# A change to a kernel

A Trainium2 kernel in Tile for eight cores. Each change is traced through the code before it is run; then its result is given, and at the end why.

## The reference

~~~python
import math
import jax, jax.numpy as jnp
from jax import lax
import numpy as np
D_MODEL = 2048
BATCH = 1
SEQ = 256
DEPTH = 2
N_A_LAYERS = DEPTH // 2
N_B_LAYERS = DEPTH - N_A_LAYERS
CONV_WIDTH = 31
HEAD_DIM = 128
N_HEADS = D_MODEL // HEAD_DIM
N_KV_HEADS = 4
GROUP = N_HEADS // N_KV_HEADS
WINDOWS = (128, 512, 2048)
DILATIONS = (1, 4, 16)
BLOCK = 128
PAD_UNIT = math.lcm(*DILATIONS) * BLOCK
ROPE_THETA = 500000.0
ROT_DIM = HEAD_DIM // 4
D_FF = 4 * D_MODEL
NORM_EPS = 1e-6
LN_EPS = 1e-5
kernel_name = "yoco_conformer_dilated_hybrid"
def rmsnorm(x, g):
    x32 = x.astype(jnp.float32)
    y = x32 * lax.rsqrt(jnp.mean(x32 * x32, axis=-1, keepdims=True) + NORM_EPS)
    return (y * g.astype(jnp.float32)).astype(x.dtype)
def layernorm(x, g, b):
    x32 = x.astype(jnp.float32)
    mu = jnp.mean(x32, axis=-1, keepdims=True)
    xc = x32 - mu
    var = jnp.mean(xc * xc, axis=-1, keepdims=True)
    y = xc * lax.rsqrt(var + LN_EPS) * g.astype(jnp.float32) + b.astype(jnp.float32)
    return y.astype(x.dtype)
def rope_tables(seq):
    pos = jnp.arange(seq, dtype=jnp.float32)
    inv = ROPE_THETA ** (-jnp.arange(0, ROT_DIM, 2, dtype=jnp.float32) / ROT_DIM)
    ang = pos[:, None] * inv[None, :]
    return jnp.cos(ang), jnp.sin(ang)
def partial_rope(x, cos, sin):
    half = ROT_DIM // 2
    shape = (1, x.shape[1]) + (1,) * (x.ndim - 3) + (half,)
    c = cos.reshape(shape).astype(x.dtype)
    s = sin.reshape(shape).astype(x.dtype)
    x1 = x[..., :half]
    x2 = x[..., half:ROT_DIM]
    return jnp.concatenate([x1 * c - x2 * s, x2 * c + x1 * s, x[..., ROT_DIM:]], axis=-1)
def conformer_conv(y, w_in, b_in, w_dw, b_dw, ln_g, ln_b, w_out, b_out):
    u = y @ w_in + b_in
    a, gate = jnp.split(u, 2, axis=-1)
    u = a * jax.nn.sigmoid(gate)
    u = lax.conv_general_dilated(
        u, w_dw[:, None, :], window_strides=(1,), padding=[(CONV_WIDTH - 1, 0)],
        dimension_numbers=("NWC", "WIO", "NWC"), feature_group_count=u.shape[-1]) + b_dw
    u = jax.nn.silu(layernorm(u, ln_g, ln_b))
    return u @ w_out + b_out
def sq_relu_mlp(y, w_in, w_out):
    h = jax.nn.relu(y @ w_in)
    return (h * h) @ w_out
def shared_kv(h, g, w_kv, cos, sin):
    B, S, _ = h.shape
    kv = rmsnorm(h, g) @ w_kv
    k, v = jnp.split(kv, 2, axis=-1)
    k = partial_rope(k.reshape(B, S, N_KV_HEADS, HEAD_DIM), cos, sin)
    v = v.reshape(B, S, N_KV_HEADS, HEAD_DIM)
    return k, v
def _with_prev_block(t):
    prev = jnp.pad(t[:, :-1], ((0, 0), (1, 0)) + ((0, 0),) * (t.ndim - 2))
    return jnp.concatenate([prev, t], axis=2)
def dilated_branch(q, k, v, dil, steps):
    B, Sp, KVH, G, hd = q.shape
    n = Sp // dil // BLOCK
    qb = q.reshape(B, n, BLOCK, dil, KVH, G, hd)
    kw = _with_prev_block(k.reshape(B, n, BLOCK, dil, KVH, hd))
    vw = _with_prev_block(v.reshape(B, n, BLOCK, dil, KVH, hd))
    s = jnp.einsum("bncrhgd,bnkrhd->bnrhgck", qb, kw,
                   preferred_element_type=jnp.float32) * (1.0 / math.sqrt(hd))
    c = jnp.arange(BLOCK)[:, None]
    j = jnp.arange(2 * BLOCK)[None, :]
    dist = c + BLOCK - j
    band = (dist >= 0) & (dist <= steps)
    first = (jnp.arange(n) == 0)[:, None, None]
    valid = band[None] & ~(first & (j < BLOCK)[None])
    s = jnp.where(valid[None, :, None, None, None], s, -jnp.inf)
    m = jnp.max(s, axis=-1, keepdims=True)
    p = jnp.exp(s - m)
    l = jnp.sum(p, axis=-1, keepdims=True)
    o = jnp.einsum("bnrhgck,bnkrhd->bncrhgd", p.astype(v.dtype), vw)
    l_t = jnp.transpose(l[..., 0], (0, 1, 5, 2, 3, 4))
    lse = jnp.transpose((m + jnp.log(l))[..., 0], (0, 1, 5, 2, 3, 4))
    o = o.astype(jnp.float32) / l_t[..., None]
    return o.reshape(B, Sp, KVH, G, hd), lse.reshape(B, Sp, KVH, G)
def dilated_mixture(q, k, v):
    S = q.shape[1]
    Sp = -(-S // PAD_UNIT) * PAD_UNIT
    pad = Sp - S
    q = jnp.pad(q, ((0, 0), (0, pad), (0, 0), (0, 0), (0, 0)))
    k = jnp.pad(k, ((0, 0), (0, pad), (0, 0), (0, 0)))
    v = jnp.pad(v, ((0, 0), (0, pad), (0, 0), (0, 0)))
    outs, lses = [], []
    for win, dil in zip(WINDOWS, DILATIONS):
        o, lse = dilated_branch(q, k, v, dil, win // dil)
        outs.append(o)
        lses.append(lse)
    w = jax.nn.softmax(jnp.stack(lses, axis=0), axis=0)
    o = jnp.einsum("ibshg,ibshgd->bshgd", w, jnp.stack(outs, axis=0))
    return o[:, :S].astype(q.dtype)
def dilated_attn_layer(y, k, v, w_q, w_o, cos, sin):
    B, S, _ = y.shape
    q = partial_rope((y @ w_q).reshape(B, S, N_KV_HEADS, GROUP, HEAD_DIM), cos, sin)
    o = dilated_mixture(q, k, v)
    return o.reshape(B, S, N_HEADS * HEAD_DIM) @ w_o
def setup_float32(seed: int = 0) -> dict:
    key = jax.random.key(0)
    ks = jax.random.split(key, 20)
    D = D_MODEL
    f32 = jnp.float32
    def nrm(k, shape, scale):
        return jax.random.normal(k, shape, f32) * scale
    return {
        "x": nrm(ks[0], (BATCH, SEQ, D), 1.0),
        "norm_mix": 1.0 + nrm(ks[1], (DEPTH, D), 0.01),
        "norm_mlp": 1.0 + nrm(ks[2], (DEPTH, D), 0.01),
        "conv_w_in": nrm(ks[3], (N_A_LAYERS, D, 2 * D), D ** -0.5),
        "conv_b_in": nrm(ks[4], (N_A_LAYERS, 2 * D), 0.02),
        "conv_w_dw": nrm(ks[5], (N_A_LAYERS, CONV_WIDTH, D), CONV_WIDTH ** -0.5),
        "conv_b_dw": nrm(ks[6], (N_A_LAYERS, D), 0.02),
        "conv_ln_g": 1.0 + nrm(ks[7], (N_A_LAYERS, D), 0.01),
        "conv_ln_b": nrm(ks[8], (N_A_LAYERS, D), 0.02),
        "conv_w_out": nrm(ks[9], (N_A_LAYERS, D, D), D ** -0.5),
        "conv_b_out": nrm(ks[10], (N_A_LAYERS, D), 0.02),
        "kv_norm": 1.0 + nrm(ks[11], (D,), 0.01),
        "w_kv": nrm(ks[12], (D, 2 * N_KV_HEADS * HEAD_DIM), D ** -0.5),
        "attn_w_q": nrm(ks[13], (N_B_LAYERS, D, N_HEADS * HEAD_DIM), D ** -0.5),
        "attn_w_o": nrm(ks[14], (N_B_LAYERS, N_HEADS * HEAD_DIM, D), (N_HEADS * HEAD_DIM) ** -0.5),
        "mlp_w_in": nrm(ks[15], (DEPTH, D, D_FF), D ** -0.5),
        "mlp_w_out": nrm(ks[16], (DEPTH, D_FF, D), D_FF ** -0.5),
        "final_norm": 1.0 + nrm(ks[17], (D,), 0.01),
    }
def reference_float32(x, norm_mix, norm_mlp, conv_w_in, conv_b_in, conv_w_dw, conv_b_dw,
              conv_ln_g, conv_ln_b, conv_w_out, conv_b_out, kv_norm, w_kv,
              attn_w_q, attn_w_o, mlp_w_in, mlp_w_out, final_norm):
    S = x.shape[1]
    cos, sin = rope_tables(S)
    h = x
    k_sh = None
    v_sh = None
    for layer in range(DEPTH):
        y = rmsnorm(h, norm_mix[layer])
        if layer < N_A_LAYERS:
            a = layer
            h = h + conformer_conv(y, conv_w_in[a], conv_b_in[a], conv_w_dw[a], conv_b_dw[a],
                                   conv_ln_g[a], conv_ln_b[a], conv_w_out[a], conv_b_out[a])
        else:
            j = layer - N_A_LAYERS
            h = h + dilated_attn_layer(y, k_sh, v_sh, attn_w_q[j], attn_w_o[j], cos, sin)
        h = h + sq_relu_mlp(rmsnorm(h, norm_mlp[layer]), mlp_w_in[layer], mlp_w_out[layer])
        if layer == N_A_LAYERS - 1:
            k_sh, v_sh = shared_kv(h, kv_norm, w_kv, cos, sin)
    return rmsnorm(h, final_norm)
_drawn_inputs = setup_float32
def setup_float32(seed=0):
    import zlib
    import numpy as np
    out = dict(_drawn_inputs(seed))
    spreads = {}
    factors = {'norm_mix': 8.0,
     'norm_mlp': 5.094,
     'conv_b_in': 4.06,
     'conv_ln_g': 7.894,
     'conv_ln_b': 4.591,
     'conv_b_out': 2.69,
     'kv_norm': 34.566,
     'final_norm': 32.13,
     'conv_b_dw': 4.216}
    for name, (base, spread) in spreads.items():
        noise = np.random.default_rng([zlib.crc32(name.encode()), seed]).standard_normal(out[name].shape)
        drawn = base * np.exp(spread * noise) if base else spread * noise
        out[name] = __import__('jax').numpy.asarray(drawn.astype(out[name].dtype))
    for name, factor in factors.items():
        out[name] = (out[name] * factor).astype(out[name].dtype)
    return out
def setup_inputs():
    return {k: jnp.asarray(v).astype(jnp.bfloat16) for k, v in setup_float32(0).items()}
def reference(**inputs):
    out = reference_float32(**{k: v.astype(jnp.float32) for k, v in inputs.items()})
    return jax.tree.map(lambda v: v.astype(jnp.bfloat16), out)
~~~

## The kernel

This version passes the check below. Parts that the changes do not touch are left out, as marked.

~~~python
import math
import numpy as np
import concourse.bass as bass
from concourse import mybir
BF = mybir.dt.bfloat16
F16 = mybir.dt.float16
F32 = mybir.dt.float32
I32 = mybir.dt.int32
ACT = mybir.ActivationFunctionType
OP = mybir.AluOpType
AX = mybir.AxisListType
ALL = ("core_a", "core_b", "hbm")
# ... lines 13 to 61 left out
def kernel(tc, ins, outs):
# ... lines 63 to 68 left out
    with ExitStack() as st:
# ... lines 70 to 78 left out
        def load(dst, src_):
            i = nc.sync.dma_start(out=dst, in_=src_)
# ... lines 81 to 86 left out
        early = mp.tile([128, 16384], BF, name="mw", tag="mw")
        xs = [early[:, 2048 * h: 2048 * h + 2048] for h in range(2)]
        xT = early[:, 4096:8192].bitcast(F16).rearrange("p (k t) -> p k t", k=16)
# ... lines 90 to 97 left out
        src = ins["conv_w_in"][0, :, :].rearrange("(k p) (two r c) -> p k two r c", p=128, two=2, r=8)
        for q in range(4):
            for two in (1, 0):
                load(wci[:, 4 * q: 4 * q + 4, two, :], src[:, 4 * q: 4 * q + 4, two, bass.ds(pid, 1), :])
# ... lines 102 to 132 left out
        blank = early[:, 12288:12800]
        nc.vector.memset(blank, 0.0)
        warm_bank = pt.tile([128, 512], F32, name="warm", tag="ptr")
        def warm(n, cols=512):
            for _ in range(n):
# ... lines 138 to 156 left out
        nc.gpsimd.dma_start(
            out=colsB[0:4, :],
            in_=ins["conv_b_in"][0, :].rearrange("(two r t p) -> r two t p", two=2, r=8, p=128)[bass.ds(pid, 1), :, :, :])
# ... lines 160 to 183 left out
        art = [[recv([128, 2, 8, 64], f"ar{h}{t}") for t in range(2)] for h in range(2)]
        ar = [[art[h][c // 2][:, c % 2, :, :] for c in range(4)] for h in range(2)]
        orr = [[art[h][t][:].rearrange("p c r f -> p (c r f)").rearrange("p (r a) -> p r a", r=8) for t in range(2)] for h in range(2)]
        sr = [[recv([128, 8, 4 if i == 0 else 3 if (h, i) == (1, 4) else 2], f"sr{h}_{i}", F32) for i in range(5)] for h in range(2)]
# ... lines 188 to 191 left out
        def allgather(dst, src_):
            s = cc.sems[nsem[0]]
            nsem[0] += 1
            inc = cc.remote_dma_broadcast_einops(dst, src_, remote_sem=s, repeat="R p a -> S p R a")
            cc.wait_inc(s, inc, acquire=[dst])
        def allgather2(dst, src_, dst2, src2):
            s = cc.sems[nsem[0]]
            nsem[0] += 1
            inc = cc.remote_dma_broadcast_einops(dst, src_, remote_sem=s, repeat="R p a -> S p R a")
            inc += cc.remote_dma_broadcast_einops(dst2, src2, remote_sem=s, repeat="R p a -> S p R a")
            cc.wait_inc(s, inc, acquire=[dst, dst2])
        def alltoall(dst, src_):
            s = cc.sems[nsem[0]]
            nsem[0] += 1
            inc = cc.remote_dma_broadcast_einops(dst, src_, remote_sem=s, rearrange="R p S f -> S p R f")
            cc.wait_inc(s, inc, acquire=[dst])
# ... lines 208 to 226 left out
        scale = [None, None]
        def set_scale(h, n16):
            s = cp.tile([128, 2], F32, name=f"scale{h}", tag=f"scale{h}", bufs=3)
            nc.vector.tensor_scalar(out=s[:, 0:1], in0=n16[:], scalar1=0.0625, scalar2=1.0, op0=OP.mult, op1=OP.min)
            nc.vector.reciprocal(out=s[:, 1:2], in_=s[:, 0:1])
            scale[h] = s
        def row_of(col):
            p = pt.tile([128, 128], F32, name="prow", tag="ptr")
            mm(p[:], col.broadcast_to([128, 128]), idf[:], True, True)
            r = kp.tile([128, 128], F32, name="rowb", bufs=3)
            nc.scalar.activation(out=r[:], in_=p[:], func=ACT.Copy)
            return r
        def cols_of(raw, n, name):
            p = pt.tile([128, n], BF, name="pcol", tag="ptr")
            nc.tensor.transpose(p[:], raw[:], idb[0:n, 0:n])
            c = cp.tile([128, n], F32, name=name)
            nc.vector.tensor_copy(out=c[:], in_=p[:])
            return c
        gx = cols_of(colsA, 16, "gx")
        dwc = cp.tile([128, 4, 16], BF, name="dwc")
        diag = wp.tile([128, 4, 16, 64], BF, name="diag", tag="diag")
        def diags(g, e):
            e.tensor_tensor(out=diag[:, g, :, :], in0=pair[:].unsqueeze(1).broadcast_to([128, 16, 64]),
                            in1=dwc[:, g, :].unsqueeze(2).broadcast_to([128, 16, 64]), op=OP.mult)
        def transpose_x(h, k):
            p = pt.tile([128, 4, 128], BF, name="ptx", tag="ptr")
            for j in range(4):
                nc.tensor.transpose(p[:, j, :], xs[h][:, 128 * (k + j): 128 * (k + j) + 128], idb[:])
            return lambda whole=False: evacuate_x(h, k, p, whole)
        def evacuate_x(h, k, p, whole=False):
            if whole:
                nc.vector.tensor_tensor(out=xT[:, k: k + 4, 128 * h: 128 * h + 128], in0=p[:],
                                        in1=gx[:, k: k + 4].unsqueeze(2).broadcast_to([128, 4, 128]), op=OP.mult)
                return
            for j in range(4):
                dst, col = xT[:, k + j, 128 * h: 128 * h + 128], gx[:, k + j: k + j + 1]
                if k % 8:
                    nc.scalar.activation(out=dst, in_=p[:, j, :], func=ACT.Copy, scale=col)
                else:
                    nc.vector.tensor_scalar(out=dst, in0=p[:, j, :], scalar1=col, scalar2=None, op0=OP.mult)
# ... lines 267 to 276 stand in the diff
            nc.vector.scalar_tensor_tensor(out=w[:], in0=ssx[:, 0:1], scalar=-1.0, in1=ssx[:, 1:2], op0=OP.mult, op1=OP.subtract)
            yield
            nc.vector.tensor_scalar(out=w[:], in0=w[:], scalar1=EPS, scalar2=None, op0=OP.subtract)
            yield
            y = kp.tile([128, 1], F32, name="nwt")
            t = kp.tile([128, 1], F32, name="nwt2")
            nc.vector.tensor_scalar(out=y[:].bitcast(I32), in0=w[:].bitcast(I32), scalar1=-0.5,
                                    scalar2=float(0x5F3759DF - 2 ** 30), op0=OP.mult, op1=OP.add)
            yield
            for c in (3.0, 12.0):
                nc.vector.scalar_tensor_tensor(out=t[:], in0=w[:], scalar=y[:], in1=y[:], op0=OP.mult, op1=OP.mult)
                yield
                nc.vector.scalar_tensor_tensor(out=y[:], in0=t[:], scalar=c, in1=y[:], op0=OP.add, op1=OP.mult)
                yield
            rxs[h] = kp.tile([128, 1], F32, name="ratio")
            nc.vector.tensor_scalar(out=rxs[h][:], in0=y[:], scalar1=0.0625, scalar2=None, op0=OP.mult)
            yield
            set_scale(h, y)
            yield
        KORD = list(range(0, 16, 2)) + list(range(1, 16, 2))
        SC = 1.0 / math.sqrt(128.0)
        kvT = cp.tile([128, 2, 2, 128], F16, name="kvT")
        vv = cp.tile([128, 2, 128], F16, name="vv")
        def ktile(buf, k):
            return buf[k % 2][:, k // 2, :]
        def glu(h, t, pa, pg, row):
            g = kp.tile([128, 128], F32, name="gl", tag="gl", bufs=6)
            nc.vector.tensor_tensor(out=g[:], in0=pg, in1=row[:], op=OP.mult)
            nc.scalar.activation(out=g[:], in_=g[:], func=ACT.Sigmoid, bias=cb[:, 2 + t: 3 + t])
            a = kp.tile([128, 128], F32, name="al", tag="gl", bufs=6)
            nc.vector.tensor_tensor(out=a[:], in0=pa, in1=row[:], op=OP.mult)
            def fin():
                for q in range(2):
                    own, far = slice(64 * q, 64 * q + 64), slice(64 - 64 * q, 128 - 64 * q)
                    s0 = 32 + 128 * h
                    nc.vector.scalar_tensor_tensor(out=u[own, 2 * t + q, s0 - q: s0 - q + 128], in0=a[own, :], scalar=cb[own, t: t + 1],
                                                   in1=g[own, :], op0=OP.add, op1=OP.mult)
                    nc.scalar.activation(out=u[far, 2 * t + q, s0 - 1 + q: s0 + 127 + q], in_=u[own, 2 * t + q, s0 - q: s0 - q + 128],
                                         func=ACT.Copy)
            return fin
        def norm_scale(h, t):
            y = kp.tile([128, 128], F16, name="y16", bufs=3)
            nc.vector.tensor_scalar(out=y[:], in0=res[h][:, 128 * t: 128 * t + 128], scalar1=scale[h][:, 0:1], scalar2=None, op0=OP.mult)
            return y
        def norm_pay(y, t, gain):
            q = pt.tile([128, 128], F16, name="ptr", tag="ptr")
            nc.tensor.transpose(q[:], y[:], idh[:])
            pay = kp.tile([128, 128], F16, name="pay", tag="pay", bufs=4)
            if gain is None:
                nc.vector.tensor_copy(out=pay[:], in_=q[:])
            else:
                nc.vector.tensor_scalar(out=pay[:], in0=q[:], scalar1=gain[:, t: t + 1], scalar2=None, op0=OP.mult)
            return pay
        def square_sum(h, t, ss):
            sq = kp.tile([128, 128], F32, name="sq", tag="gl", bufs=6)
            nc.scalar.activation(out=sq[:], in_=res[h][:, 128 * t: 128 * t + 128], func=ACT.Square, accum_out=ss[:, t: t + 1])
        def norm_ratio(h, i, between=None, first=None):
            tot = kp.tile([128, 1], F32, name="tot")
            nc.vector.tensor_reduce(out=tot[:], in_=sr[h][i][:, :, 0:2], axis=AX.XY, op=OP.add)
            n16 = rms16(tot[:], between)
            rc = kp.tile([128, 1], F32, name="ratio")
            nc.vector.tensor_scalar(out=rc[:], in0=n16[:], scalar1=scale[h][:, 1:2], scalar2=0.0625, op0=OP.mult, op1=OP.mult)
            first and first(rc)
            set_scale(h, n16)
            return rc
        def bank():
# ... lines 343 to 349 stand in the diff
                for _ in x_rstd_steps(0, ssx):
                    pass
                rx = rxs[0]
                yield
                pu = [bank() for _ in range(4)]
                for q in range(3):
                    for m in (2, 3, 0, 1):
                        for k in range(4 * q, 4 * q + 4):
                            mm(pu[m][:, 0:128], wci[:, k, m // 2, 128 * (m % 2): 128 * (m % 2) + 128], xT[:, k, 0:128], k == 0, False)
                yield
                fins = []
                for t in range(2):
                    for m in (2 + t, t):
                        for k in range(12, 16):
                            mm(pu[m][:, 0:128], wci[:, k, m // 2, 128 * t: 128 * t + 128], xT[:, k, 0:128], False, k == 15)
                    if t == 0:
                        row = row_of(rx[:])
                    fins.append(glu(0, t, pu[t][:, 0:128], pu[2 + t][:, 0:128], row))
                for k in (0, 4, 8):
# ... lines 369 to 388 stand in the diff
                    ps.append(p)
                for _ in rx_steps[1]:
                    pass
                row = row_of(rxs[1][:])
                fins = [glu(1, t, ps[t][:, 0:128], ps[t][:, 128:256], row) for t in range(2)]
                for fin in fins:
                    fin()
            yield
            ps = [bank() for _ in range(2)]
            ss = kp.tile([128, 4], F32, name="ss4")
            for t in range(2):
                o = ps[t][:, 0:128]
                mm(o, ones[:], brow[:, 0, 128 * t: 128 * t + 128], True, False)
                for q in range(2):
                    for n in range(16):
                        s0 = 128 * h + 2 * n + 2
                        mm(o[:, 64 * q: 64 * q + 64], u[:, 2 * t + q, s0: s0 + 128], diag[:, 2 * t + q, n, :], False, q == 1 and n == 15)
                    yield
# ... lines 407 to 419 stand in the diff
            w = kp.tile([128, 1], F32, name="rstd")
            nc.vector.scalar_tensor_tensor(out=w[:], in0=tot[:, 0:1], scalar=tot[:, 0:1], in1=tot[:, 1:2], op0=OP.mult, op1=OP.subtract)
            nc.vector.tensor_scalar(out=w[:], in0=w[:], scalar1=0.0, scalar2=LN_EPS * 2048.0 * 2048.0, op0=OP.min, op1=OP.subtract)
            mu = kp.tile([128, 1], F32, name="mu")
            nc.vector.tensor_scalar(out=mu[:], in0=tot[:, 0:1], scalar1=1.0 / 2048, scalar2=None, op0=OP.mult)
            r = inv_sqrt(w, other)
            nmr = kp.tile([128, 1], F32, name="nmr")
            nc.vector.scalar_tensor_tensor(out=nmr[:], in0=mu[:], scalar=-1.0, in1=r[:], op0=OP.mult, op1=OP.mult)
            zs = [kp.tile([128, 128], F16, name="z", tag="z", bufs=4) for _ in range(2)]
            nc.vector.tensor_scalar(out=zs[0][:], in0=ps[0][:, 0:128], scalar1=mu[:], scalar2=r[:], op0=OP.subtract, op1=OP.mult)
            nc.scalar.activation(out=zs[1][:], in_=ps[1][:, 0:128], func=ACT.Identity, scale=r[:], bias=nmr[:])
            yield
            vs = []
            for t in range(2):
                q = pt.tile([128, 128], F16, name="ptr", tag="ptr")
                nc.tensor.transpose(q[:], zs[t][:], idh[:])
                v = kp.tile([128, 128], F32, name="al", tag="gl", bufs=6)
                if t:
                    nc.scalar.activation(out=v[:], in_=q[:], func=ACT.Identity, scale=lng[:, 1:2], bias=cb[:, 7:8])
                else:
                    nc.vector.tensor_scalar(out=v[:], in0=q[:], scalar1=lng[:, 0:1], scalar2=cb[:, 6:7], op0=OP.mult, op1=OP.add)
                sv = kp.tile([128, 128], F32, name="gl", tag="gl", bufs=6)
                vs.append((v, sv))
            for v, sv in vs:
                nc.scalar.activation(out=sv[:], in_=v[:], func=ACT.Sigmoid)
            for t in range(2):
                pay = kp.tile([128, 128], F16, name="pay", tag="pay", bufs=4)
                nc.vector.tensor_tensor(out=pay[:], in0=vs[t][0][:], in1=vs[t][1][:], op=OP.mult)
                allgather(yr[0][h][t][:], pay[:])
            yield
            yield from proj_norm(h, 1, yr[0][h], wco, brow[:, 1, :], xown[:, h, :], cb[:, 8:10], yr[1][h])
        def proj_norm(h, i, buf, w, bias_row, old, gain, dst):
            p = bank()
            if bias_row is not None:
                mm(p[:, 0:256], ones[:], bias_row, True, False)
            for n, k in enumerate(KORD):
                if n == 8 and bias_row is None:
                    yield "oa"
                mm(p[:, 0:256], ktile(buf, k), w[:, k, :], n == 0 and bias_row is None, n == 15)
            ss = kp.tile([128, 2], F32, name="ss2")
            for t in range(2):
                cs = slice(128 * t, 128 * t + 128)
                nc.vector.tensor_tensor(out=res[h][:, cs], in0=p[:, cs], in1=old[:, cs], op=OP.add)
            ys = [norm_scale(h, t) for t in range(2)]
            for t in range(2):
                square_sum(h, t, ss)
            yield "ob"
            pays = [norm_pay(ys[t], t, gain) for t in range(2)]
            allgather(dst[0][:], pays[0][:])
            allgather2(dst[1][:], pays[1][:], sr[h][i][:], ss[:])
            yield "pay"
        ratios = {}
        def mlp(h, i, win, wout, buf, last):
            hid = kp.tile([128, 8, 128], F16, name="hid")
            def relu_square(g, p):
                rl = kp.tile([128, 4, 128], F32, name="rl", tag="f2k", bufs=2)
# ... lines 476 to 482 stand in the diff
                    pbs.append(bank()[:].rearrange("p (m t) -> p m t", m=4))
                for n, k in enumerate(KORD):
                    if n == 8:
                        yield f"f{f}a"
                    mm(pbs[-1][:, f % 4, :], win[:, k, 128 * f: 128 * f + 128], ktile(buf, k), n == 0, n == 15)
                if f == ratio_at:
                    ratios[h] = norm_ratio(h, i)
                if f == row_at:
                    row = row_of(ratios[h][:])
# ... lines 492 to 499 stand in the diff
                return wout[:, k, :].rearrange("p (s c) -> p s c", s=8)[:, s0: s1, 64 * c: 64 * c + 64]
            def reduce(c):
                red = kp.tile([128, 64], F32, name="red")
                nc.vector.tensor_reduce(out=red[:], in_=ar[h][c].rearrange("p r c -> p c r"), axis=AX.X, op=OP.add)
                rs = res[h][:, 64 * c: 64 * c + 64]
                nc.vector.tensor_tensor(out=rs, in0=rs, in1=red[:], op=OP.add)
            def while_sending(t):
                if h == 0:
                    some_q(4 if t == 0 else 1)
            def send(t):
                if last:
                    cs = slice(128 * t, 128 * t + 128)
                    f = kp.tile([128, 128], BF, name="fin", bufs=4)
                    nc.vector.tensor_tensor(out=f[:], in0=res[h][:, cs], in1=gfin[:, cs], op=OP.mult)
                    square_sum(h, t, ss)
                    if t:
                        allgather(sr[h][4][:], ss[:])
                    allgather(yr[0][h][t][:].bitcast(BF), f[:])
                else:
                    y = norm_scale(h, t)
                    while_sending(t)
                    pay = norm_pay(y, t, None)
                    square_sum(h, t, ss)
                    if t:
# ... lines 524 to 572 stand in the diff
                nc.vector.tensor_tensor(out=f[:, 0:64], in0=res[h][:, cs], in1=gfin[:, cs], op=OP.mult)
                sq = kp.tile([128, 128], F32, name="sq", tag="gl", bufs=6)
                nc.scalar.activation(out=sq[:, 0:64], in_=res[h][:, cs], func=ACT.Square, accum_out=ss[:, 1:2])
                allgather(yr[0][h][1][:, :, 0:64].bitcast(BF), f[:, 0:64])
                cs = slice(192, 256)
                banks = [bank() for _ in range(2)]
                for b in banks:
                    mm(b[:, 0:64], idf[:], res[h][:, cs], True, False)
                for b in banks:
                    for r in range(8):
                        mm(b[:, 0:64], idh[:], ar[h][3][:, r, :], False, r == 7)
                nc.scalar.activation(out=sq[:, 64:128], in_=banks[0][:, 0:64], func=ACT.Square, accum_out=ss[:, 2:3])
                nc.vector.tensor_tensor(out=f[:, 64:128], in0=banks[1][:, 0:64], in1=gfin[:, cs], op=OP.mult)
                allgather(sr[h][4][:], ss[:])
                allgather(yr[0][h][1][:, :, 64:128].bitcast(BF), f[:, 64:128])
            else:
                reduce(3)
                send(1)
            yield "s1"
        def attn(h):
            def rotation(dst, src_, tab, n):
                def table(a, b):
                    return tab[:, 64 * h + a: 64 * h + b].unsqueeze(1).broadcast_to([128, n, b - a])
                ta = kp.tile([128, 2, 32], F32, name="ta")
                tb = kp.tile([128, 2, 32], F32, name="tb")
                yield nc.vector.tensor_tensor(out=ta[:, 0:n, :], in0=src_[:, :, 0:32], in1=table(0, 32), op=OP.mult)
                yield nc.vector.tensor_tensor(out=tb[:, 0:n, 0:16], in0=src_[:, :, 16:32], in1=table(32, 48), op=OP.mult)
                yield nc.vector.tensor_tensor(out=tb[:, 0:n, 16:32], in0=src_[:, :, 0:16], in1=table(48, 64), op=OP.mult)
                yield nc.vector.tensor_tensor(out=dst[:, :, 0:32], in0=ta[:, 0:n, :], in1=tb[:, 0:n, :], op=OP.add)
            pkv = pt.tile([128, 1, 128], F32, name="pkv", tag="ptr")
            p = bank()
            def kv_mm(ns):
                for n in ns:
                    mm(pkv[:, 0, :], ktile(yr[0][h], KORD[n]), wqkv[:, KORD[n], 256:384], n == 0, n == 15)
            def q_mm(ns):
                for n in ns:
                    mm(p[:, 0:256], ktile(yr[0][h], KORD[n]), wqkv[:, KORD[n], 0:256], n == 0, n == 15)
            kv_mm(range(8))
            yield "kva"
            q_mm(range(8))
            yield "qa"
            kv_mm(range(8, 16))
            kr = kp.tile([128, 1, 128], F32, name="kr", tag="gl", bufs=6)
            nc.scalar.activation(out=kr[:, :, 32:128], in_=pkv[:, :, 32:128], func=ACT.Copy)
            turn = rotation(kr, pkv, rope_kv, 1)
            count = [0]
            def between():
                count[0] += 1
                if count[0] > 4:
                    next(turn, None)
            kq = kp.tile([128, 1, 128], F16, name="kq", tag="z", bufs=4)
            def scaled_kq(rc):
                for _ in turn:
# ... lines 626 to 639 left out
            psb = bank()
# ... lines 641 to 646 left out
            nc.scalar.activation(out=qf[:], in_=pv[:, :, 0:32], func=ACT.Copy, scale=rc[:])
            qk = kp.tile([128, 2, 128], F16, name="qk")
            nc.scalar.activation(out=qk[:, :, 32:128], in_=pv[:, :, 32:128], func=ACT.Copy, scale=rc[:])
            for _ in rotation(qk, qf, rope, 2):
# ... lines 651 to 657 left out
            nc.vector.tensor_copy(out=kvT[:, h, :, :].unsqueeze(2),
                                  in_=yr[1][h][0][:].rearrange("p (two g) d -> p two g d", two=2)[:, :, bass.ds(pid // 2, 1), :])
# ... lines 660 to 664 left out
            nc.scalar.activation(out=vv[:, h, :], in_=pvt[:], func=ACT.Copy)
# ... lines 666 to 671 left out
            for j in range(2):
                nc.scalar.activation(out=pe[:, j, 0:nk], in_=ps[:, j, 0:nk], func=ACT.Exp, scale=SC, bias=nm[:, j: j + 1],
# ... lines 674 to 678 left out
            for j in range(2):
# ... lines 680 to 682 left out
                if j:
                    nc.scalar.activation(out=pT[j][:, 0: h + 1, :], in_=pp[:, 0: h + 1, :], func=ACT.Copy)
# ... lines 685 to 687 left out
            for j in range(2):
# ... lines 689 to 692 left out
                if j:
                    nc.scalar.activation(out=pay[:], in_=o[:], func=ACT.Copy)
# ... lines 695 to 698 left out
            yield from proj_norm(h, 3, orr[h], wo, None, res[h], cb[:, 10:12], yr[1][h])
        def finish(h):
            tot = kp.tile([128, 1], F32, name="tot")
            nc.vector.tensor_reduce(out=tot[:], in_=sr[h][4][:], axis=AX.XY, op=OP.add)
            rc = kp.tile([128, 1], F32, name="ratio")
            nc.scalar.activation(out=rc[:], in_=tot[:], func=ACT.Sqrt, scale=1.0 / 2048, bias=eps[:])
            nc.vector.reciprocal(out=rc[:], in_=rc[:])
            ob = kp.tile([128, 8, 2, 128], BF, name="ob", tag="part")
            for i, (t, r0, r1) in enumerate(((0, 5, 8), (0, 0, 2), (1, 0, 2), (0, 2, 5), (1, 2, 5), (1, 5, 8))):
                rs = slice(r0, r1)
                dst, src_ = ob[:, rs, t, :], yr[0][h][t][:, rs, :].bitcast(BF)
                if i == 0:
                    nc.scalar.activation(out=dst, in_=src_, func=ACT.Copy, scale=rc[:])
                else:
                    nc.vector.tensor_scalar(out=dst, in0=src_, scalar1=rc[:], scalar2=None, op0=OP.mult)
            for r0, r1, eng in ((0, 2, nc.sync), (2, 5, nc.sync), (5, 8, nc.scalar)):
                eng.dma_start(out=out[0, 128 * h: 128 * h + 128, 256 * r0: 256 * r1],
                              in_=ob[:, r0: r1, :, :].rearrange("p r t c -> p (r t c)"))
        def run(gens, order):
            for ch in order:
                next(gens[int(ch)], None)
        def go(gen, name):
            for got in gen:
                if got == name:
                    return
            raise ValueError(name)
        conv_gen = [conv(0), conv(1)]
        run(conv_gen, "0")
        pdw = pt.tile([128, 4, 16], BF, name="pdw", tag="ptr")
        for g in range(4):
            nc.tensor.transpose(pdw[:, g, :], dwr[:, g, :, :].rearrange("n s c -> n (s c)"), idb[0:16, 0:16])
        nc.vector.tensor_copy(out=dwc[:], in_=pdw[:])
        diags(0, nc.vector)
        for g in range(1, 4):
            diags(g, nc.gpsimd)
        run(conv_gen, "00")
        cb = cols_of(colsB, 16, "cb")
        lng = cp.tile([128, 2], F32, name="lng")
        nc.vector.tensor_scalar(out=lng[:], in0=cb[:, 4:6], scalar1=128.0, scalar2=None, op0=OP.mult)
        run(conv_gen, "0")
        run(conv_gen, "0001")
# ... lines 740 to 763 stand in the diff
        load_cols(wo, ins["attn_w_o"][0, :, :])
        wide[0] = False
        win1 = load_in(1)
        wout1 = load_out(1)
        gfin = cp.tile([128, 256], BF, name="gfin")
        load(gfin[:], ins["final_norm"][:].rearrange("(o c) -> o c", o=1).broadcast_to([128, 256]))
        cq = cols_of(colsC, 32, "cq")
        wqkv = wp.tile([128, 16, 384], F16, name="wqkv", tag="wci")
        def scale_kv(ks):
            for k in ks:
                nc.scalar.activation(out=wqkv[:, k, 256:384], in_=wraw[:, k, 256:384], func=ACT.Copy, scale=cq[:, 16 + k: 17 + k])
        unscaled = list(range(16))
        def some_q(n=1):
            for k in unscaled[:n]:
                nc.vector.tensor_scalar(out=wqkv[:, k, 0:256], in0=wraw[:, k, 0:256], scalar1=cq[:, k: k + 1], scalar2=None, op0=OP.mult)
            del unscaled[:n]
        go(mA, "c03")
# ... lines 781 to 787 stand in the diff
        scale_kv(range(8, 12))
# ... lines 789 to 804 stand in the diff
        go(mB, "c12")
# ... lines 806 to 812 stand in the diff
        go(nA, "f2")
        go(mB, "s1")
        ratios[0] = norm_ratio(0, 3)
        go(b, "q")
        go(nA, "f3a")
        go(b, "k")
        go(nA, "f3")
        go(b, "m")
        go(nA, "f4")
        go(b, "qT")
        go(nA, "f5")
        go(b, "s")
        go(nA, "f7")
        go(b, "p")
        go(nA, "c00")
        go(b, "o")
        go(nA, "c21")
        go(b, "ob")
        go(nA, "c02")
        go(b, "pay")
        go(nA, "s0")
        go(nB, "f2")
        nc.scalar.preload_act_table(ACT.Sqrt)
        go(nA, "s1")
        go(nB, "f4")
        finish(0)
        go(nB, "s1")
        finish(1)
~~~

## The check

Each version is built for the chip and then run in the instruction-level simulator with its race detector on. The run must end, and the outputs must be finite and agree with the reference within bounds. A version can fail by a data race, a semaphore race, a deadlock, NaN or inf, wrong values, a read of memory that it has not written, or a refusal by the build. The simulator fills memory that was never written with NaN and refuses most reads of bytes that still belong to an earlier tile. Tile gives a tile its slot at its first write; tiles of one tag take their slots in the order in which the code first writes them, while other ready work may be reordered; a deadlock over slots is found when the kernel is built.

## Change 1, to the kernel above

~~~diff
--- before.py
+++ after.py
@@ -267,10 +267,12 @@
         def x_square(h):
             ssx = kp.tile([128, 2], F32, name="ssx")
             for c in range(2):
+                if c and h:
+                    yield ssx
                 sqx = early[:, 8192 + 2048 * h + 1024 * c: 9216 + 2048 * h + 1024 * c]
                 nc.scalar.activation(out=sqx, in_=xs[h][:, 1024 * c: 1024 * c + 1024], func=ACT.Square,
                                      scale=1.0 / math.sqrt(2048.0), accum_out=ssx[:, c: c + 1])
-            return ssx
+            yield ssx
         rx_steps, rxs, early_x = {}, {}, []
         def x_rstd_steps(h, ssx):
             w = kp.tile([128, 1], F32, name="rstd")
@@ -343,7 +345,7 @@
             return pm.tile([128, 512], F32, name="pmm", tag="pmm")
         def conv(h):
             if h == 0:
-                ssx = x_square(0)
+                ssx = next(x_square(0))
                 for k in range(0, 16, 4):
                     transpose_x(0, k)()
                 yield
@@ -369,20 +371,24 @@
                     early_x.append(transpose_x(1, k))
                 for fin in fins:
                     fin()
-                early_x[0](True)
-                early_x[1]()
-                early_x[2](True)
+                for ev in early_x:
+                    ev(True)
+                squares = x_square(1)
+                next(squares)
             else:
                 early_x.append(transpose_x(1, 12))
                 yield
                 early_x[3](True)
-                rx_steps[1] = x_rstd_steps(1, x_square(1))
+                for _ in range(4):
+                    next(rx_steps[1])
                 yield
                 ps = []
                 for t in range(2):
                     p = bank()
                     for two in (1, 0):
                         for k in range(16):
+                            if k == 8 and t and not two:
+                                yield
                             mm(p[:, 128 * two: 128 * two + 128], wci[:, k, two, 128 * t: 128 * t + 128], xT[:, k, 128:256], k == 0, k == 15)
                         if two == 0 or t:
                             yield
@@ -407,13 +413,13 @@
                 nc.vector.tensor_reduce(out=ss[:, t: t + 1], in_=o, axis=AX.X, op=OP.add)
                 sq = kp.tile([128, 128], F32, name="sq", tag="gl", bufs=6)
                 nc.scalar.activation(out=sq[:], in_=o, func=ACT.Square, scale=math.sqrt(2048.0), accum_out=ss[:, 2 + t: 3 + t])
+                if t == 0 and h == 0:
+                    rx_steps[1] = x_rstd_steps(1, next(squares))
                 if t:
                     allgather(sr[h][0][:], ss[:])
                     yield
-            later = [0]
             def other():
-                later[0] += 1
-                if h == 0 and later[0] > 2:
+                if h == 0:
                     next(rx_steps[1], None)
             tot = kp.tile([128, 2], F32, name="tot2")
             nc.vector.tensor_reduce(out=tot[:], in_=sr[h][0][:].rearrange("p r (j t) -> p j r t", j=2), axis=AX.XY, op=OP.add)
@@ -476,7 +482,7 @@
                 nc.vector.scalar_tensor_tensor(out=rl[:], in0=p, scalar=0.0, in1=row[:].unsqueeze(1).broadcast_to([128, 4, 128]),
                                                op0=OP.max, op1=OP.mult)
                 nc.scalar.activation(out=hid[:, 4 * g: 4 * g + 4, :], in_=rl[:], func=ACT.Square, scale=0.25)
-            ratio_at, row_at, relu_at = (None, 4, 5) if h != last else (3, 5, 5)
+            ratio_at, row_at, relu_at = (None, 4, 6 if h else 5) if h != last else (3, 5, 5)
             pbs = []
             for f in range(8):
                 if f % 4 == 0:
@@ -492,8 +498,8 @@
                 if f == relu_at:
                     relu_square(0, pbs[0])
                 yield f"f{f}"
-            relu_square(1, pbs[1])
-            yield "r"
+            if last or not h:
+                relu_square(1, pbs[1])
             part = kp.tile([128, 4, 8, 64], F16, name="part", tag="part")
             ss = kp.tile([128, 3], F32, name="ss3") if last and h else kp.tile([128, 2], F32, name="ss2")
             def wk(k, c, s0, s1):
@@ -524,49 +530,53 @@
                         allgather2(yr[0][h][1][:], pay[:], sr[h][2][:], ss[:])
                     else:
                         allgather(yr[0][h][0][:], pay[:])
-            early_k = 3 if h == 0 else 0
             outb = [None] * 5
-            def out_mm(c, ks):
-                for k in ks:
+            def out_mm(c, q):
+                for k in range(2 * q, 2 * q + 2):
                     if k == 0:
-                        outb[c] = bank()[:, 0: 512 if c < 3 else 256].rearrange("p (s c) -> p s c", c=64)
-                    w = wk(k, c, 0, 8) if c < 3 else wk(k, 3, 4 * (c - 3), 4 * (c - 3) + 4)
+                        outb[c] = bank()[:, 0: 256 if c == 4 or (last and c == 3) else 512].rearrange("p (s c) -> p s c", c=64)
+                    if last and c >= 3:
+                        w = wk(k, 3, 4 * (c - 3), 4 * (c - 3) + 4)
+                    else:
+                        w = wk(k, c, 0, 8)
                     mm(outb[c], hid[:, k, :], w, k == 0, k == 7)
-            for c in range(early_k):
-                for q in range(2):
-                    out_mm(c, range(2 * q, 2 * q + 2))
-                    yield f"c{c}{q}"
-            for c in range(3):
-                for q in range(2 if c < early_k else 0, 4):
-                    out_mm(c, range(2 * q, 2 * q + 2))
-                    if q < 3:
-                        yield f"c{c}{q}"
-                p = outb[c]
-                nc.scalar.activation(out=part[:, c, :, :], in_=p, func=ACT.Copy, scale=16.0)
+            def exchange(c):
+                nc.scalar.activation(out=part[:, c, :, :], in_=outb[c], func=ACT.Copy, scale=16.0)
                 alltoall(ar[h][c], part[:, c, :, :])
-                if c:
+                if 0 < c < 3:
                     reduce(c - 1)
-                yield f"c{c}3"
-            for half in range(2):
-                out_mm(3 + half, range(4))
-                yield f"h{half}a"
-                out_mm(3 + half, range(4, 8))
-                p = outb[3 + half]
-                dst = part[:, 3, 4 * half: 4 * half + 4, :]
-                if half:
-                    nc.scalar.activation(out=dst, in_=p, func=ACT.Copy, scale=16.0)
-                    alltoall(ar[h][3], part[:, 3, :, :])
-                    if not last:
-                        yield "h1"
-                    send(0)
-                    reduce(2)
-                    yield "s0"
-                else:
-                    if last:
+            if last:
+                early = [(c, q) for c in range(3) for q in range(2)] if h == 0 else []
+                order = early + [(c, q) for c in range(3) for q in range(4) if (c, q) not in early]
+            elif h == 0:
+                order = [(c, q) for c in range(3) for q in range(2)] + [(3, 0), (3, 1)] + [(c, q) for q in (2, 3) for c in range(4)]
+            else:
+                order = [(c, q) for c in range(4) for q in range(4)]
+            for c, q in order:
+                out_mm(c, q)
+                if q == 3:
+                    exchange(c)
+                yield f"c{c}{q}"
+                if (h, last, c, q) == (1, False, 0, 1):
+                    relu_square(1, pbs[1])
+                    yield "r"
+            if last:
+                for half in range(2):
+                    for q in range(4):
+                        out_mm(3 + half, q)
+                        if q == 1:
+                            yield f"h{half}a"
+                    p = outb[3 + half]
+                    dst = part[:, 3, 4 * half: 4 * half + 4, :]
+                    if half:
+                        nc.scalar.activation(out=dst, in_=p, func=ACT.Copy, scale=16.0)
+                        alltoall(ar[h][3], part[:, 3, :, :])
+                    else:
                         nc.vector.tensor_scalar(out=dst, in0=p, scalar1=16.0, scalar2=None, op0=OP.mult)
-                    else:
-                        nc.scalar.activation(out=dst, in_=p, func=ACT.Copy, scale=16.0)
-                    yield "h0"
+                        yield "h0"
+            send(0)
+            reduce(2)
+            yield "s0"
             if last and h:
                 cs = slice(128, 192)
                 f = kp.tile([128, 128], BF, name="fin", bufs=4)
@@ -740,24 +750,25 @@
         for h in range(2):
             nc.gpsimd.tensor_copy(out=xown[:, h, :], in_=xs[h].rearrange("p (r c) -> p r c", r=8)[:, bass.ds(pid, 1), :].rearrange("p r c -> p (r c)"))
         run(conv_gen, "00")
-        run(conv_gen, "11" + "1" + "00" )
+        run(conv_gen, "1111" + "00" + "1")
         colsC = cp.tile([32, 128], BF, name="colsC")
         nc.gpsimd.dma_start(out=colsC[0:16, :], in_=rows(ins["norm_mix"][1, :], 16))
         nc.gpsimd.dma_start(out=colsC[16:32, :], in_=rows(ins["kv_norm"][:], 16))
-        run(conv_gen, "1101011")
+        run(conv_gen, "1" + "11" + "0" + "11" + "0" + "1")
         wraw = wp.tile([128, 16, 384], BF, name="wraw", tag="diag")
-        run(conv_gen, "111")
+        run(conv_gen, "1")
         for k in range(0, 16, 4):
             for j in (k, k + 2):
                 load(wraw[:, j: j + 2, 256:384], ins["w_kv"][128 * j: 128 * j + 256, :].rearrange("(k p) c -> p k c", p=128))
             for j in (k, k + 2):
                 load(wraw[:, j: j + 2, 0:256], ins["attn_w_q"][0, 128 * j: 128 * j + 256, :].rearrange("(k p) c -> p k c", p=128))
         mA, mB = [mlp(h, 1, win0, wout0, yr[1][h], False) for h in range(2)]
-        go(mA, "f4")
+        go(mA, "f2")
         run(conv_gen, "1")
-        go(mA, "c11")
+        go(mA, "f6")
         run(conv_gen, "1")
-        go(mA, "c21")
+        go(mA, "f7")
+        go(mA, "c00")
         run(conv_gen, "1")
         nc.scalar.preload_act_table(ACT.Exp)
         wo = wp.tile([128, 16, 256], BF, name="wo", tag="wco")
@@ -781,7 +792,7 @@
         scale_kv(range(0, 4))
         todo = iter([some_q] * 4 + [lambda: go(mA, "c13")])
         ratios[1] = norm_ratio(1, 1, lambda: next(todo, lambda: None)())
-        go(mA, "h1")
+        go(mA, "c33")
         scale_kv(range(4, 8))
         go(mB, "f2")
         go(mA, "s0")
@@ -789,16 +800,16 @@
         go(mB, "f4")
         go(mA, "s1")
         scale_kv(range(12, 16))
-        go(mB, "f5")
+        go(mB, "f6")
         some_q(16)
-        go(mB, "f6")
+        go(mB, "f7")
         a, b = attn(0), attn(1)
         go(a, "k")
-        go(mB, "f7")
+        go(mB, "c00")
         go(a, "m")
-        go(mB, "c00")
+        go(mB, "r")
         go(a, "qT")
-        go(mB, "c01")
+        go(mB, "c02")
         go(a, "s")
         go(mB, "c11")
         go(a, "p")
@@ -806,7 +817,7 @@
         go(a, "o")
         go(mB, "c23")
         go(a, "ob")
-        go(mB, "h0")
+        go(mB, "c31")
         go(a, "pay")
         go(mB, "s0")
         nA, nB = [mlp(h, 3, win1, wout1, yr[1][h], True) for h in range(2)]
~~~

### Trace

1. Hunks in order.
- `x_square` becomes a generator. For h=1 it pauses between its two Square halves (`early`, `ssx`).
- conv(0) takes `next(x_square(0))`.
- `early_x` is evacuated whole. The first half-square of h=1 is issued in conv(0). conv(1) advances `rx_steps[1]` four times and gains one yield at k==8.
- `rx_steps[1]` is created in conv(0) after t=0, and `other` loses its count.
- `relu_at` is 6 for mB. For mB the second `relu_square` moves behind c01.
- The output loop is rewritten with `out_mm(c, q)` and `exchange`. mA holds four `pmm` banks open, and column block 3 becomes one 512-wide bank when not `last`.
- The driver strings and `go` names change.

2. Is `rx_steps[1]` there when conv(1) uses it? conv(0) yields, counted: Y1 after the transposes, Y2 after the statistics, Y3 after q<3, Y4 the common `yield`, Y5 and Y6 for t=0, Y7 and Y8 for t=1, Y9 after the allgather, Y10 z, Y11 payload, Y12 "ob", Y13 "pay". The code after Y6 runs `rx_steps[1] = x_rstd_steps(1, next(squares))`. The driver does "0", "00", "0", then "0001", which reaches Y7 and then Z1 of conv(1). conv(1)'s four `next` calls lie between Z1 and Z2, in the later "1111". The object exists. `squares` is a local of conv(0), set before Y4.

3. Does the generator give complete sums? For h=0 the test `if c and h` never holds, so one `next` runs both halves and returns `ssx`. For h=1 the first `next` stops before c=1, having written column 0. The second writes column 1, then reaches `yield ssx`. Both columns precede `in0=ssx[:, 0:1]` and `in1=ssx[:, 1:2]`. The square targets `early[:, 10240:12288]`, clear of `xT` (4096:8192) and of `blank` (12288 on).

4. Can the bare `next(rx_steps[1])` run out? Yields: two for `w`, one for `y`, four in the loop over (3.0, 12.0), one for the ratio, one for `set_scale`: nine. `other` first runs in the Y9 to Y10 segment, after Z2, so the four bare calls take steps 1 to 4. `other` uses a default, and `for _ in rx_steps[1]` finishes before `row_of(rxs[1][:])`.

5. The tags `rstd`, `nwt` and `nwt2` are now first written by the x chain. If conv(0)'s `w` had to wait for that chain's slot, would it close a cycle? The chain's remaining steps read only its own tiles (`w`, `y`, `t` and the scale tile), so by data its release does not depend on conv(0)'s statistics. The body of `inv_sqrt` is left out; it is handed `other`. No cycle follows from the printed lines.

6. conv(1) yields: Z1, Z2, Z3 (t=0), Z4 (t=1, two=1), Z5 (k==8), Z6, Z7 after the fins, Z8 to Z11 for the depthwise loop, Z12 allgather, Z13, Z14, Z15 "ob", Z16 "pay". Driver: "1111" gives Z2 to Z5, "00" gives Y10 and Y11, "1" gives Z6. The next string gives Z7, Z8, Z9, Y12, Z10, Z11, Y13, Z12. The lone "1" gives Z13, and three single runs give Z14, Z15, Z16. Both generators reach "pay". `wraw` (tag `diag`) is loaded after Z13, past the last `diag` read before Z11. `wo` (tag `wco`) is loaded after Z16, past the `wco` reads. `scale[1]` is set by Z7, before `norm_scale` in Z14 to Z15.

7. Does the mid-group yield at k==8 break accumulation? The two=1 group of that bank is finished before two=0 starts, so only one group is open there. conv(0)'s matmuls in the gap go to other `bank()` tiles. The Trainium skill's PSUM page says a `first_mm` clears only the bank it writes, by quadrant, so the open group keeps its bits.

8. The same page bears on mA's four open groups. Its order is (0,0),(0,1),(1,0),(1,1),(2,0),(2,1),(3,0),(3,1), then (0,2) to (3,2), then (0,3) to (3,3). Each c takes its own bank at k==0, so starting c=1 leaves c=0's bits alone. `k == 0` starts and `k == 7` ends each chain, with k running 0,1 | 2,3 | 4,5 | 6,7.

9. Are four banks available? `pu = [bank() for _ in range(4)]` interleaves four chains over q, so at least four slots must coexist. While mA's four are open its `pbs` are released, because `if last or not h: relu_square(1, pbs[1])` precedes them. conv(1)'s `proj_norm` bank, written before f7, is read out by the residual add at Z15. mB's first bank comes at `go(mB, "f2")`, after c33. No fifth tile must be written before an open chain can end.

10. mB: `relu_at` is 6 because 1 != False, and `row` is made at f==4 from `ratios[1]`, set earlier. c00 and c01 read `hid` 0 to 3, written by `relu_square(0)`. Indices 4 to 7 are written after c01, and first read at q=2. `pbs[1]` now overlaps outb[0] and attention a's `p` and `psb`. Would a slot wait there be circular? `pbs[1]` is freed by `relu_square(1)`, which needs only `row` and an `rl` slot; outb[0] is freed by its own chain. By data, neither waits on attention a.

11. Shapes of block 3. Not `last`: bank 512 wide, 512 × 4 = 2048 bytes, one bank; `wk(k, 3, 0, 8)` is [128,8,64], and `part[:, 3, :, :]` matches. `last`: c=3 and c=4 get 256 columns with s ranges 0:4 and 4:8, matching `part[:, 3, 4*half: ...]`. The copies are ScalarE or VectorE reads of PSUM into SBUF, which is legal. The whole evacuation has one PSUM input, `p`, and `gx` in SBUF.

12. Reductions: exchange(1) does reduce(0) and exchange(2) does reduce(1), both before `send(0)` reads columns 0:128. Then come reduce(2) and, later, reduce(3) before send(1). Every `alltoall` for c=0 to 3 still occurs once, so the consumed semaphores keep their number, one each. mA's last read of `ar[0]`, at "s1", comes before attention a writes through `orr`.

13. `go` names. mA: f2, f6, f7, c00, c03, c13, c33, s0, s1; after c03 the next yields are c13, c23, c33. If `rms16`, left out, makes fewer than five calls to `between`, c33 still passes c13. mB: f2, f4, f6, f7, c00, r, c02, c11, c12, c23, c31, s0, later s1; all exist in c-major order, r after c01. nA: f7, c00, c21, c02, s0; early covers (0..2, 0..1), then (0,2). nB: f2, f4, s1. No ValueError.

14. The local `early` in `mlp` hides the outer tile only inside `mlp`, which does not use that tile. It is unset when not `last`, and unread there.

15. Weighing: no fault was found. The riskiest new access is mB's c00 and c01 ahead of the second `relu_square`, closed by `for k in range(2 * q, 2 * q + 2)`, which keeps k at 3 or below. Remaining doubt sits in slot counts and `inv_sqrt`, both left out. The forecast is a pass.

Verdict before the run: it passes the check (chance of passing: 87 in 100).

### Result

The version passed the check.

## Why change 1 passed

A near version gave wrong values:

~~~text
AssertionError: relative error 6.776631e-01 > 2e-2
assert 0.6776630952084954 < 0.02
~~~

From that version to this one:

~~~diff
--- before.py
+++ after.py
@@ -544,5 +544,5 @@
                 nc.scalar.activation(out=part[:, c, :, :], in_=outb[c], func=ACT.Copy, scale=16.0)
                 alltoall(ar[h][c], part[:, c, :, :])
-                if c:
+                if 0 < c < 3:
                     reduce(c - 1)
             if last:
~~~

The easiest place to break is the addition of column block 2 in the first MLP layer. `exchange(c)` now serves c = 0 to 3 when `last` is false, and the shared tail after it still runs `send(0)` and `reduce(2)`. `reduce` is not idempotent: `nc.vector.tensor_tensor(out=rs, in0=rs, in1=red[:], op=OP.add)` adds into `res` in place.

The guard `if 0 < c < 3:` gives `reduce(0)` at c = 1, `reduce(1)` at c = 2 and nothing at c = 3. The tail adds block 2 once, then `reduce(3)` adds block 3 once.

The near version differs only in `if c:`. At c = 3 it calls `reduce(2)`, and the tail calls it again, so `res[h][:, 128:192]` receives its MLP sum twice, on every core and for both h. The values are finite and ordered, hence only the comparison fails: `0.6776630952084954 < 0.02`. The message names no column, so this tie is by reading. The last layer calls `exchange` for c = 0 to 2 only, where both guards act alike. The rule, one addition per block, comes from the code and the reference's `h = h + sq_relu_mlp(...)`.

On a chip. No chip run of this version is shown, and a pass in the simulator leaves that open.

The trace in hindsight. The forecast was right. Step 12 decided it by counting the reductions, though it never tested c = 3 against the upper bound of the guard, and step 15 named another access as riskiest.

Step 7 is false: "conv(0)'s matmuls in the gap go to other `bank()` tiles". Between Z5 and Z6 the "00" runs Y9 to Y11, whose printed TensorE work is transposes into `pt` tiles tagged `ptr`; `proj_norm` takes its bank after Y11.

Step 12 is too wide: "later, reduce(3) before send(1)" fails for `last and h`, which adds block 3 by matmuls and calls neither.

Step 5 rested on the unseen `inv_sqrt`, step 9 on an unprinted slot count, and step 10's `psb` overlap on left-out lines. The pass settles these doubts for the build and the simulator.

To carry over. When a helper with a side effect, here an in-place add into `res`, starts serving more loop indices, list every call per index on each path, the unchanged tail included, and check that each block is added exactly once.
